# A change to a kernel

A Trainium2 kernel in Tile for eight cores. Each change is traced through the code before it is run; then its result is given, and at the end why.

## The inputs

From the reference program:

~~~python
D_MODEL = 1024
BATCH = 1
SEQ = 256
DEPTH = 1
ATTN_HEADS = 8
ATTN_WIDTH = D_MODEL // 2
ATTN_HEAD_DIM = ATTN_WIDTH // ATTN_HEADS
MLSTM_HEADS = 4
MLSTM_WIDTH = D_MODEL - ATTN_WIDTH
MLSTM_HEAD_DIM = MLSTM_WIDTH // MLSTM_HEADS
IN_COLS = 3 * ATTN_WIDTH + 2 * MLSTM_WIDTH
CONV_WIDTH = 4
MLSTM_CHUNK = 64
MOBA_BLOCK = 256
MOBA_TOPK = 3
MOBA_QCHUNK = 32
D_FF = ((8 * D_MODEL // 3 + 127) // 128) * 128
N_MOD = 9
EPS = 1e-6
kernel_name = 'hymba_moba_mlstm_macaron_adaln'
_first_inputs = setup_float32
_narrow_inputs = setup_float32
~~~

The reference program's inputs, by name, type and shape, before any split over the cores:

~~~text
x: bfloat16 [1, 256, 1024]
c: bfloat16 [1, 1024]
w_ada: bfloat16 [1, 1024, 9216]
b_ada: bfloat16 [1, 9216]
ffn1_norm: bfloat16 [1, 1024]
ffn1_w_gate: bfloat16 [1, 1024, 2816]
ffn1_w_up: bfloat16 [1, 1024, 2816]
ffn1_w_down: bfloat16 [1, 2816, 1024]
mix_norm: bfloat16 [1, 1024]
w_in: bfloat16 [1, 1024, 2560]
conv_w: bfloat16 [1, 4, 512]
conv_b: bfloat16 [1, 512]
w_q_m: bfloat16 [1, 4, 128, 128]
w_k_m: bfloat16 [1, 4, 128, 128]
w_v_m: bfloat16 [1, 4, 128, 128]
w_if: bfloat16 [1, 1536, 8]
b_if: bfloat16 [1, 8]
mlstm_norm: bfloat16 [1, 512]
mlstm_skip: bfloat16 [1, 512]
attn_norm: bfloat16 [1, 512]
w_out: bfloat16 [1, 1024, 1024]
ffn2_norm: bfloat16 [1, 1024]
ffn2_w_gate: bfloat16 [1, 1024, 2816]
ffn2_w_up: bfloat16 [1, 1024, 2816]
ffn2_w_down: bfloat16 [1, 2816, 1024]
final_norm: bfloat16 [1024]
~~~

## The kernel

This version passes the check below. Parts that the changes do not touch are left out, as marked.

~~~python
from concourse import bass, mybir
BF = mybir.dt.bfloat16
FH = mybir.dt.float16
F32 = mybir.dt.float32
I32 = mybir.dt.int32
AF = mybir.ActivationFunctionType
ALU = mybir.AluOpType
AX = mybir.AxisListType
ET = mybir.EngineType
ALL = ("core_a", "core_b", "hbm")
HEAD = ("core_a", "core_b")
EPS = 1e-6
PIECES = ((0, 4), (4, 6), (6, 8))
def input_shard_spec():
    return {
        "c": (None, ALL),
        "w_ada": (None, ALL, None),
        "ffn1_w_gate": (None, None, ALL),
        "ffn1_w_up": (None, None, ALL),
        "ffn1_w_down": (None, ALL, None),
        "ffn2_w_gate": (None, None, ALL),
        "ffn2_w_up": (None, None, ALL),
# ... lines 23 to 32 left out
def kernel(tc, ins, outs):
    nc = tc.nc
    G = [list(range(8))]
    V, S, PE, GP, SP = nc.vector, nc.scalar, nc.tensor, nc.gpsimd, nc.sync
    def after(dma, ev):
        tc.add_manual_dep(dma.ins, ev.ins.name, mybir.DependencyInfo(mybir.DependencyClass.Sync, mybir.DependencyReason.DATA), reason="load order")
# ... lines 39 to 41 left out
    ):
        def ps(name):
            return pa.tile([128, 512], F32, name=name, tag="a")
        def pst(name, dt=BF):
            return pa.tile([128, 1024], dt, name=name, tag="a")
        def T(name, shape, dt=F32):
            return sb.tile(list(shape), dt, name=name)
# ... lines 49 to 51 left out
        ag4 = T("ag4", [128, 8, 32])
        r1 = [T(f"r1{i}", [128, 8, 32 * (b - a)], BF) for i, (a, b) in enumerate(PIECES)]
        h2a = [T(f"h2{h}", [128, 8, 128], FH) for h in "ab"]
        gr = T("gr", [128, 8, 4])
        mixar = T("mixar", [128, 4, 32], BF)
        mixmr = T("mixmr", [128, 8, 32], BF)
        h3a = [T(f"h3{h}", [128, 8, 128], BF) for h in "ab"]
        r2 = [T(f"r2{i}", [128, 8, 32 * (b - a)], BF) for i, (a, b) in enumerate(PIECES)]
# ... lines 60 to 65 left out
        wg1, wu1, wg2, wu2 = (T(n, [128, 8, 352], BF) for n in ("wg1", "wu1", "wg2", "wu2"))
        wd1, wd2 = (T(n, [128, 3, 1024], BF) for n in ("wd1", "wd2"))
        win = T("win", [128, 8, 448], BF)
        woa = T("woa", [128, 4, 1024], BF)
# ... lines 70 to 79 left out
        ):
            sems = dict(zip([id(t) for t in shared], cc.sems))
            def exchange(dst, src, repeat=None, rearrange=None, sizes=None):
                kw = dict(repeat=repeat) if repeat else dict(rearrange=rearrange)
                s = sems[id(dst)]
                n = cc.remote_dma_broadcast_einops(dst[:], src, remote_sem=s, sizes=sizes, **kw)
                cc.wait_inc(s, n, acquire=[dst[:]])
            def allgather(dst, src):
                exchange(dst, src, repeat="R p f -> S p R f")
            def alltoall(dst, src):
                exchange(dst, src, rearrange="R p S f -> S p R f")
            x2d = ins["x"][0]
            wa = ins["w_ada"][0]
            def ld(dst, src, ev=None, eng=SP):
                d = eng.dma_start(out=dst, in_=src)
                if ev is not None:
                    after(d, ev)
                return d
            def kp(src):
                return src.rearrange("(k p) f -> p k f", p=128)
            def ld_ada(c0, c1, ev=None):
                ld(ada[:, c0 * 128:c1 * 128], wa[:, c0 * 128:c1 * 128], ev)
            def ld_down(dst, src, ev=None):
                ld(dst[:, 0:2, :], kp(src[0][0:256, :]), ev)
                ld(dst[0:96, 2, :], src[0][256:352, :], ev)
# ... lines 105 to 152 left out
            def warm(n):
                p = ps("warm")
                for _ in range(n):
                    PE.matmul(p[:, 0:256], lhsT=dummy[:, 0:128], rhs=dummy[:], start=True, stop=True)
            def rsqrt(nm, src, scale, shape):
                x, y = T(nm + "x", shape), T(nm + "y", shape)
                S.activation(x[:], src, AF.Ln, scale=scale, bias=epst[0:shape[0], :])
                S.activation(y[:], x[:], AF.Exp, scale=-0.5)
                return y
            mods = T("mods", [128, 72])
            cons = T("cons", [128, 104])
            def ada_piece(c0, c1, dst, nm, copy):
                p = ps(nm + "p")
                n = c1 - c0
                for j in range(n):
                    PE.matmul(p[:, j:j + 1], lhsT=ada[:, (c0 + j) * 128:(c0 + j + 1) * 128], rhs=ct[:], start=True, stop=True)
                snd = T(nm + "s", [128, n])
                e = copy(snd[:], p[:, 0:n])
                allgather(dst, snd[:])
                return e
            def ada_sum(c0, c1, src, nm):
                t = T(nm + "t", [128, c1 - c0])
                V.tensor_reduce(t[:], src[:].rearrange("p r c -> p c r"), axis=AX.X, op=ALU.add)
                V.tensor_tensor(mods[:, c0:c1], t[:], cons[:, c0:c1], ALU.add)
            def norm_scale(nm, sc_col, norm_col):
                t = T(nm, [128, 8])
                V.scalar_tensor_tensor(t[:], in0=mods[:, sc_col:sc_col + 8], scalar=1.0, in1=cons[:, norm_col:norm_col + 8], op0=ALU.add, op1=ALU.mult)
                return t
# ... lines 181 to 201 left out
            dg1 = T("dg1", [128, 2, 128], FH)
            xT = [ps(f"xT{i}") for i in range(4)]
            ada_sum(0, 16, ag1, "ad1")
            A1 = norm_scale("A1", 8, 72)
            for t in range(2):
                V.tensor_scalar(dg1[:, t, :], identh[:], rst[:, t:t + 1], None, op0=ALU.mult)
            for k in range(8):
                for t in range(2):
                    c0 = (k % 2) * 256 + t * 128
# ... lines 211 to 215 left out
            for j, n in enumerate(("w_q_m", "w_k_m", "w_v_m")):
                ld(wqkv[:, j, :], ins[n][0, 0])
            ld(wif[:], ins["w_if"][0].rearrange("(w p) g -> p w g", p=128))
            ld(wg2[:], kp(ins["ffn2_w_gate"][0]))
            ld(bif[:], ins["b_if"][0:1, :])
            ld(rows2[0:4, :], ins["conv_w"][0])
            ld(rows2[4:5, :], ins["conv_b"][0:1, :])
            ld(rows2[5:6, :], ins["mlstm_skip"][0:1, :])
            ld(rows2[6:7, :], ins["mlstm_norm"][0:1, :])
            ld(an[:], ins["attn_norm"][0].rearrange("(q c) -> q c", c=4))
            ld(win[:, :, 0:128], wi[:, :, bass.ds(1536 + (pid // 2) * 128, 128)])
            h1 = T("h1", [128, 8, 256], FH)
            KORD = (0, 2, 1, 3, 4, 6, 5, 7)
            for k in KORD:
# ... lines 230 to 232 left out
                else:
                    V.tensor_scalar(h1[:, k, :], src, A1[:, k:k + 1], mods[:, k:k + 1], op0=ALU.mult, op1=ALU.add)
            FT = ((0, 128), (128, 128), (256, 96))
            def ffn(nm, rhs, kord, wg, wu, wd, gcol, recv, pre=None, mid=None):
                act = T(nm + "act", [128, 3, 256], BF)
                sg = T(nm + "sg", [128, 3, 256])
                pg = [ps(nm + "pg") for _ in FT]
                for i, (f0, fs) in enumerate(FT):
                    for n, k in enumerate(kord):
                        PE.matmul(pg[i][0:fs, 0:256], lhsT=wg[:, k, f0:f0 + fs], rhs=rhs(k), start=n == 0, stop=n == 7)
                    S.activation(sg[0:fs, i, :], pg[i][0:fs, 0:256], AF.Silu)
                    if i == 0 and pre:
                        pre()
                S.preload_act_table_set("natural_log_exp_and_others")
                hg = T(nm + "hg", [128, 8])
                for i, (f0, fs) in enumerate(FT):
                    pu = ps(nm + "pu")
                    for n, k in enumerate(kord):
                        PE.matmul(pu[0:fs, 0:256], lhsT=wu[:, k, f0:f0 + fs], rhs=rhs(k), start=n == 0, stop=n == 7)
                    V.tensor_tensor(act[0:fs, i, :], sg[0:fs, i, :], pu[0:fs, 0:256], ALU.mult)
                    if i == 0 and mid:
                        mid()
                    if i == 1:
                        V.tensor_scalar(hg[:], mods[:, gcol:gcol + 8], 1.0, 0.5, op0=ALU.add, op1=ALU.mult)
                part = [T(f"{nm}part{i}", [128, 8, 32 * (b - a)], BF) for i, (a, b) in enumerate(PIECES)]
                pd = {}
                def down(d, i):
                    f0, fs = FT[i]
                    if d not in pd:
                        pd[d] = ps(nm + "pd")
                    PE.matmul(pd[d][:, 0:256], lhsT=wd[0:fs, i, d * 128:(d + 1) * 128], rhs=act[0:fs, i, :], start=i == 0, stop=i == 2)
                for d in range(3):
                    down(d, 0)
                    down(d, 1)
                for d in range(3):
                    down(d, 2)
                for q, (a, b) in enumerate(PIECES):
                    for d in range(a, b):
                        if d >= 3:
                            for i in range(3):
                                down(d, i)
                        o = part[q][:, :, (d - a) * 32:(d - a) * 32 + 32]
                        pv = pd[d][:, 0:256].rearrange("p (s t) -> p s t", s=8)
                        if d % 2:
                            e = V.tensor_scalar(o, pv, hg[:, d:d + 1], None, op0=ALU.mult)
                        else:
                            e = S.activation(o, pv, AF.Copy, scale=hg[:, d:d + 1])
                    alltoall(recv[q], part[q][:])
                return e
            def recv_sum(nm, recv, residual):
                p = ps(nm + "pr")
                w = recv.shape[2]
                residual(p)
                for r in range(8):
                    PE.matmul(p[:, 0:w], lhsT=ident[:], rhs=recv[:, r, :], start=False, stop=r == 7, skip_group_check=True)
                return p
            def b3(ap, n=4):
                return ap.unsqueeze(2).to_broadcast([128, n, 32])
            def r3(t):
                return t[:].unsqueeze(1).to_broadcast([128, 4, 32])
            def k3(ap):
                return ap.rearrange("p (k t) -> p k t", t=32)
            class Norm:
                def __init__(self, nm):
                    self.nm = nm
                    self.sq = T(nm + "sq", [128, 256], BF)
                    self.u = [T(f"{nm}u{h}", [128, 128]) for h in "ab"]
                    self.p = ps(nm + "ss")
                def square(self, src, a, b):
                    S.activation(self.sq[:, a * 32:b * 32], src, AF.Square)
                def sum(self, a, b):
                    for k in range(a, b):
                        PE.matmul(self.p[:, 0:32], lhsT=onesb[:], rhs=self.sq[:, k * 32:(k + 1) * 32], start=k == 0, stop=k == 7)
                def scale(self, src, A, a, b):
                    c = (a % 4) * 32
                    V.tensor_tensor(k3(self.u[a // 4][:, c:c + 32 * (b - a)]), k3(src), b3(A[:, a:b], b - a), ALU.mult)
                def finish(self):
                    self.r = rsqrt(self.nm, self.p[:, 0:32], 1.0 / 1024, [128, 32])
            def norm_send(n, shcol, dst, dt):
                n.finish()
                S.preload_act_table_set("silu_and_others")
                for h in range(2):
                    V.tensor_tensor(k3(n.u[h][:]), k3(n.u[h][:]), r3(n.r), ALU.mult)
                for h in range(2):
                    o = T(f"{n.nm}h{h}", [128, 128], dt)
                    e = V.tensor_tensor(k3(o[:]), k3(n.u[h][:]), b3(mods[:, shcol + h * 4:shcol + h * 4 + 4]), ALU.add)
                    allgather(dst[h], o[:])
                return e
            vec = T("vec", [128, 7])
# ... lines 322 to 331 left out
            def f1_pre():
                ada_piece(16, 24, ag2, "ad2", V.tensor_copy)
            def f1_mid():
                ada_sum(16, 24, ag2, "ad2")
            ev2 = ffn("f1", lambda k: h1[:, k, :], KORD, wg1, wu1, wd1, 16, r1, f1_pre, f1_mid)
            def ld_win(c0, n, off, ev):
                ld(win[:, :, c0:c0 + n], wi[:, :, bass.ds(off, n)], ev)
            ld_win(320, 128, 2048 + (pid // 2) * 128, ev2)
            ld_win(128, 64, pid * 64, ev2)
            ld_win(192, 64, 1024 + pid * 64, ev2)
            ada_piece(24, 40, ag3, "ad3", V.tensor_copy)
            tp, tp2 = pst("prep"), pst("prep2")
            for j in range(3):
# ... lines 345 to 358 left out
                def add_x(p):
                    for k in range(a, b):
                        PE.matmul(p[:, (k - a) * 32:(k - a) * 32 + 32], lhsT=xown[:, k * 128:(k + 1) * 128], rhs=ident[0:32, 0:32], start=k == a, stop=False, skip_group_check=True)
# ... lines 362 to 364 left out
                if q:
                    n2.sum(*PIECES[q - 1])
            n2.sum(*PIECES[-1])
            ev3 = norm_send(n2, 24, h2a, FH)
            ld_win(256, 64, 512 + pid * 64, ev3)
            ld(woa[:], ins["w_out"][0][0:512, :].rearrange("(q c) f -> q c f", c=4), ev3)
            pw = ps("pwc")
            PE.matmul(pw[:, 0:16], lhsT=wT[:, 0, :], rhs=wif16[:, 0, :], start=True, stop=False)
            PE.matmul(pw[:, 0:16], lhsT=wT[:, 1, :], rhs=wif16[:, 1, :], start=False, stop=True)
            PE.matmul(pw[:, 16:32], lhsT=wT[:, 2, :], rhs=wif16[:, 2, :], start=True, stop=True)
            PE.matmul(pw[:, 32:48], lhsT=onesb[0:1, :], rhs=b16[:], start=True, stop=True)
            S.copy(wgate[:], pw[:, 0:32])
            S.copy(bgate[:], pw[:, 32:48])
            for q, (a, b) in enumerate(PIECES):
                S.copy(x1[:, a * 32:b * 32], x1p[q])
            for j in range(4):
                V.tensor_scalar(diag[:, j, :], ident[:], vec[:, j:j + 1], None, op0=ALU.mult)
            warm(16)
            def h2(k):
                return h2a[k // 4][:, :, (k % 4) * 32:(k % 4) * 32 + 32]
            def proj(p, c0, n):
                for k in range(8):
                    PE.matmul(p[0:n, 0:256], lhsT=win[:, k, c0:c0 + n], rhs=h2(k), start=k == 0, stop=k == 7)
            def proj_k(p, c0, n, ks):
                for k in ks:
                    PE.matmul(p[0:n, 0:256], lhsT=win[:, k, c0:c0 + n], rhs=h2(k), start=k == 0, stop=k == 7)
            p_x, p_z, p_c, p_g, p_qv = (ps(n) for n in ("p_x", "p_z", "p_c", "p_g", "p_qv"))
            proj(p_x, 0, 128)
            V.tensor_copy(xm[:, 4:260], p_x[:, 0:256])
            proj_k(p_z, 320, 128, range(0, 5))
            for j in range(4):
                PE.matmul(p_c[:, 0:256], lhsT=diag[:, j, :], rhs=xm[:, 1 + j:257 + j], start=j == 0, stop=j == 3)
            xc = T("xc", [128, 256], BF)
            S.activation(xc[:], p_c[:, 0:256], AF.Silu, bias=vec[:, 4:5])
            for t in range(2):
                PE.matmul(p_g[:, t * 16:(t + 1) * 16], lhsT=xm[:, 4 + t * 128:132 + t * 128], rhs=wgate[:, 16:32], start=t == 0, stop=False, skip_group_check=True)
            proj_k(p_z, 320, 128, range(5, 8))
            zs = T("zs", [128, 256])
            S.activation(zs[:], p_z[:, 0:256], AF.Silu)
            S.preload_act_table_set("natural_log_exp_and_others")
            proj_k(p_qv, 128, 128, range(0, 1))
            for t in range(2):
                PE.matmul(p_g[:, t * 16:(t + 1) * 16], lhsT=xc[:, t * 128:(t + 1) * 128], rhs=wgate[:, 0:16], start=False, stop=t == 1, skip_group_check=True)
            gs = T("gs", [128, 8, 4])
            ev4 = V.tensor_tensor(gs[:].rearrange("p s (t g) -> p t s g", t=2), p_g[:, 0:32].rearrange("p (t s g) -> p t s g", t=2, s=8), bgate[:].rearrange("p (s g) -> p s g", g=2).unsqueeze(1).to_broadcast([128, 2, 8, 2]), ALU.add)
            alltoall(gr, gs[:])
            proj_k(p_qv, 128, 128, range(1, 8))
            qv = T("qv", [128, 256], BF)
            V.tensor_copy(qv[:], p_qv[:, 0:256])
            ld_ada(40, 72, ev4)
            ld(wom[:], kp(ins["w_out"][0][512:1024, :]), ev4)
            zn = T("zn", [128, 256], BF)
            zsn = T("zsn", [128, 256], BF)
            V.scalar_tensor_tensor(zn[:], in0=xc[:], scalar=vec[:, 5:6], in1=zs[:], op0=ALU.mult, op1=ALU.mult)
            V.tensor_scalar(zsn[:], zs[:], vec[:, 6:7], None, op0=ALU.mult)
            p_k = ps("p_k")
            proj(p_k, 256, 64)
            kT = T("kT", [64, 256], BF)
            V.tensor_copy(kT[:], p_k[0:64, 0:256])
            p_m = ps("p_m")
            PE.matmul(p_m[:, 0:256], lhsT=wqkv[:, 0, :], rhs=xc[:], start=True, stop=True)
            PE.matmul(p_m[:, 256:512], lhsT=wqkv[:, 1, :], rhs=xc[:], start=True, stop=True)
            qm = T("qm", [128, 256], BF)
            km = T("km", [128, 256], BF)
            p_vm = ps("p_vm")
            for t in range(2):
                PE.matmul(p_vm[:, t * 128:(t + 1) * 128], lhsT=xm[:, 4 + t * 128:132 + t * 128], rhs=wqkv[:, 2, :], start=True, stop=True)
            p_W = ps("p_W")
            PE.matmul(p_W[:, 0:384], lhsT=ident[:], rhs=maskT[:], start=True, stop=False, skip_group_check=True)
            tv = pst("vT")
            for t in range(2):
                PE.transpose(tv[:, t * 64:(t + 1) * 64], qv[64:128, t * 128:(t + 1) * 128], ident[64:128, 64:128])
            v = T("v", [128, 2, 64], BF)
            p_s = [ps("p_s0"), ps("p_s1")]
            for t in range(2):
                n = 128 * (t + 1)
                PE.matmul(p_s[t][:, 0:n], lhsT=ident[:], rhs=mask[:, 256 - n:256], start=True, stop=False)
                PE.matmul(p_s[t][:, 0:n], lhsT=qv[0:64, t * 128:(t + 1) * 128], rhs=kT[:, 0:n], start=False, stop=True)
            g4 = T("g4", [128, 2, 2])
            mn, ab, el, acol = (T(n, [128, 2]) for n in ("mn", "ab", "el", "acol"))
            mnh, mnl, elh, ell, ih = (T(n, [128, 2], FH) for n in ("mnh", "mnl", "elh", "ell", "ih"))
            V.tensor_reduce(g4[:].rearrange("p a b -> p (a b)"), gr[:].rearrange("p (r d) f -> p d f r", d=2)[:, 0], axis=AX.X, op=ALU.add)
            fcol, icol = g4[:, :, 1], g4[:, :, 0]
            S.activation(ab[:], fcol, AF.Abs)
            S.activation(ab[:], ab[:], AF.Exp, scale=-1.0)
            S.activation(elh[:], ab[:], AF.Ln, bias=1.0)
            S.activation(el[:], ab[:], AF.Ln, bias=1.0)
            S.activation(km[:], p_m[:, 256:512], AF.Copy, scale=128.0 ** -0.5)
            S.copy(qm[:], p_m[:, 0:256])
            S.copy(vm[:, :, 0:128], p_vm[:, 0:256].rearrange("p (a b) -> p a b", a=2))
            S.copy(v[:].rearrange("p a b -> p (a b)"), tv[:, 0:128])
            V.tensor_scalar(mnh[:], fcol, 0.0, None, op0=ALU.min)
            V.tensor_copy(ih[:], icol)
            V.scalar_tensor_tensor(mnl[:], in0=fcol, scalar=0.0, in1=mnh[:], op0=ALU.min, op1=ALU.subtract)
            mx = T("mx", [128, 2])
            rsum = T("rsum", [128, 2])
            prob = T("prob", [128, 2, 256], BF)
            V.tensor_reduce(mx[:, 0:1], p_s[0][:, 0:128], axis=AX.X, op=ALU.max)
            V.tensor_scalar(mx[:, 0:1], mx[:, 0:1], -0.125, None, op0=ALU.mult)
            S.activation(prob[:, 0, 0:128], p_s[0][:, 0:128], AF.Exp, scale=0.125, bias=mx[:, 0:1], accum_out=rsum[:, 0:1])
            V.tensor_tensor(ell[:], el[:], elh[:], ALU.subtract)
            p_r = ps("p_r")
            p_F = ps("p_F")
            def row(lhsT, rhs, start, stop):
                PE.matmul(p_r[0:1, 0:256], lhsT=lhsT[:, 0:1], rhs=rhs[:, 0:256], start=start, stop=False, skip_group_check=True)
                PE.matmul(p_r[0:1, 128:256], lhsT=lhsT[:, 1:2], rhs=rhs[:, 0:128], start=False, stop=stop, skip_group_check=True)
            def col(m, rhs, start, stop):
                PE.matmul(p_F[:, 0:2], lhsT=m[:, 0:128], rhs=rhs[:], start=start, stop=False, skip_group_check=True)
                PE.matmul(p_F[:, 1:2], lhsT=m[:, 128:256], rhs=rhs[:, 0:1], start=False, stop=stop, skip_group_check=True)
            row(mnh, ntrib, True, False)
            for t in range(2):
                PE.matmul(p_r[0:1, t * 128:t * 128 + 128], lhsT=ih[:, t:t + 1], rhs=ident[:], start=False, stop=False, skip_group_check=True)
            row(elh, trib, False, True)
            p_ms = ps("p_ms")
            PE.matmul(p_ms[:, 0:256], lhsT=km[:, 0:128], rhs=qm[:], start=True, stop=True)
            PE.matmul(p_ms[:, 256:384], lhsT=km[:, 128:256], rhs=qm[:, 128:256], start=True, stop=True)
            col(trib, mnh, True, False)
            col(trib, mnl, False, False)
            col(ntrib, elh, False, False)
            col(ntrib, ell, False, True)
# ... lines 485 to 487 left out
            mrow = T("mrow", [1, 256], BF)
            V.tensor_tensor_scan(mrow[:], p_r[0:1, 0:256], zrow[:], 0.0, ALU.max, ALU.max)
            V.tensor_tensor(acol[:], icol, p_F[:, 0:2], ALU.subtract)
            V.tensor_reduce(mx[:, 1:2], p_s[1][:, 0:256], axis=AX.X, op=ALU.max)
            V.tensor_scalar(mx[:, 1:2], mx[:, 1:2], -0.125, None, op0=ALU.mult)
            PE.matmul(p_W[:, 0:256], lhsT=nonesb[:], rhs=mrow[:], start=False, stop=False, skip_group_check=True)
            PE.matmul(p_W[:, 256:384], lhsT=nonesb[:], rhs=mrow[:, 128:256], start=False, stop=True, skip_group_check=True)
            for t in range(2):
                PE.matmul(p_F[:, t:t + 1], lhsT=mrow[:, t * 128:t * 128 + 128], rhs=onesb[0:1, 0:1], start=False, stop=True, skip_group_check=True)
            W = T("W", [128, 384])
            em2 = T("em2", [128, 2])
            S.activation(W[:, 0:256], p_W[:, 0:256], AF.Exp, bias=acol[:, 0:1])
            S.activation(W[:, 256:384], p_W[:, 256:384], AF.Exp, bias=acol[:, 1:2])
            S.activation(prob[:, 1, 0:256], p_s[1][:, 0:256], AF.Exp, scale=0.125, bias=mx[:, 1:2], accum_out=rsum[:, 1:2])
            S.activation(em2[:], p_F[:, 0:2], AF.Exp, scale=-2.0)
            zsT = T("zsT", [128, 2, 128], BF)
            V.tensor_copy(zsT[:].rearrange("p a b -> p (a b)"), tz[:, 0:256])
            sT = T("sT", [128, 384], BF)
            V.tensor_tensor(sT[:, 0:256], p_ms[:, 0:256], W[:, 0:256], ALU.mult)
# ... lines 507 to 521 left out
            p_o = ps("p_o")
            PE.matmul(p_o[0:64, 0:256], lhsT=v[:, 0, :], rhs=prT[:, 0:256], start=True, stop=False)
            PE.matmul(p_o[0:64, 128:256], lhsT=v[:, 1, :], rhs=prT[:, 256:384], start=False, stop=True)
            mixa = T("mixa", [64, 256], BF)
            ev6 = S.copy(mixa[:], p_o[0:64, 0:256])
            exchange(mixar, mixa[:].rearrange("p (s t) -> p s t", s=8), rearrange="R (p c) S f -> S (R p) c f", sizes=dict(c=4))
            st6, mv, d2 = T("st6", [128, 2, 6]), T("mv", [128, 2, 2]), T("d2", [128, 2])
            for t in range(2):
# ... lines 530 to 536 left out
            numc = T("numc", [128, 2, 128])
            for t in range(2):
                V.tensor_scalar(numc[:, t, :], p_n[t][:, 0:128], mv[:, t, 0:1], None, op0=ALU.subtract)
            ada_piece(40, 72, ag4, "ad4", S.copy)
            hn = T("hn", [128, 2, 128], BF)
            mixm = T("mixm", [128, 256], BF)
            tpn = [ps("hnT0"), ps("hnT1")]
            for t in range(2):
                PE.matmul(tpn[t][:, 0:128], lhsT=ident[:], rhs=zn[:, t * 128:t * 128 + 128], start=True, stop=False)
            for t in range(2):
                V.scalar_tensor_tensor(hn[:, t, :], in0=numc[:, t, :], scalar=rl[:, t:t + 1], in1=zsT[:, t, :], op0=ALU.mult, op1=ALU.mult)
                PE.matmul(tpn[t][:, 0:128], lhsT=hn[:, t, :], rhs=ident[:], start=False, stop=True)
            V.tensor_copy(mixm[:, 0:128], tpn[0][:, 0:128])
            ev5 = S.copy(mixm[:, 128:256], tpn[1][:, 0:128])
            oan = T("oan", [128, 4, 32], BF)
            V.tensor_tensor(oan[:], mixar[:], an[:].unsqueeze(2).to_broadcast([128, 4, 32]), ALU.mult)
            sqa = T("sqa", [128, 128], BF)
            S.activation(k3(sqa[:]), mixar[:], AF.Square)
            alltoall(mixmr, mixm[:].rearrange("p (s t) -> p s t", s=8))
            ld(wu2[:], kp(ins["ffn2_w_up"][0]), ev5)
            p_a, p_wa = ps("p_a"), ps("p_wa")
            def wa(d):
                for c in range(4):
                    PE.matmul(p_wa[:, d * 32:d * 32 + 32], lhsT=woa[:, c, d * 128:(d + 1) * 128], rhs=oan[:, c, :], start=c == 0, stop=c == 3)
            for d in range(2):
                wa(d)
            for c in range(4):
                PE.matmul(p_a[:, 0:32], lhsT=onesb[:], rhs=sqa[:, c * 32:(c + 1) * 32], start=c == 0, stop=c == 3)
            for d in range(2, 8):
                wa(d)
            ra = rsqrt("na", p_a[:, 0:32], 1.0 / 512, [128, 32])
            ada_sum(40, 72, ag4, "ad4")
            A3 = norm_scale("A3", 56, 88)
            g2p = T("g2p", [128, 8])
            V.tensor_scalar(g2p[:], mods[:, 40:48], 1.0, None, op0=ALU.add)
            pre = T("pre", [128, 256])
            x2 = T("x2", [128, 256])
            sl = [slice(0, 128), slice(128, 256)]
            def pre_ops(h):
                p = pre[:, sl[h]]
                return (
                    lambda: V.tensor_tensor(k3(p), k3(p_wa[:, sl[h]]), r3(ra), ALU.mult),
                    lambda: V.tensor_tensor(k3(p), k3(p), b3(g2p[:, 4 * h:4 * h + 4]), ALU.mult),
                    lambda: V.tensor_tensor(p, p, x1[:, sl[h]], ALU.add),
                )
            for pair in zip(pre_ops(0), pre_ops(1)):
                for f in pair:
                    f()
            n3 = Norm("n3")
            p_wm = [ps("p_wm0"), ps("p_wm1")]
            for h in range(2):
                for d in range(4 * h, 4 * h + 4):
                    c = (d % 4) * 32
                    for r in range(4):
                        PE.matmul(p_wm[h][:, c:c + 32], lhsT=wom[:, r, d * 128:(d + 1) * 128], rhs=mixmr[:, 2 * r, :], start=r == 0, stop=r == 3)
            for h in range(2):
                V.tensor_tensor(k3(x2[:, sl[h]]), k3(p_wm[h][:, 0:128]), b3(g2p[:, h * 4:h * 4 + 4]), ALU.mult)
            for h in range(2):
                V.tensor_tensor(x2[:, sl[h]], x2[:, sl[h]], pre[:, sl[h]], ALU.add)
                n3.square(x2[:, sl[h]], 4 * h, 4 * h + 4)
            n3.sum(0, 4)
            n3.sum(4, 8)
            for h in range(2):
                n3.scale(x2[:, sl[h]], A3, 4 * h, 4 * h + 4)
            ev7 = norm_send(n3, 48, h3a, BF)
            ld_down(wd2, ins["ffn2_w_down"], ev7)
            warm(16)
            ffn("f2", lambda k: h3a[k // 4][:, :, (k % 4) * 32:(k % 4) * 32 + 32], range(8), wg2, wu2, wd2, 64, r2)
            sq = T("sq", [128, 256], BF)
            u = T("u", [128, 256], BF)
            p_t = ps("p_t")
            tp = [pst("yTa"), pst("yTb")]
            def fin_sum(a, b):
                for k in range(a, b):
                    PE.matmul(p_t[0:32, 0:1], lhsT=sq[:, k * 32:(k + 1) * 32], rhs=onesb[:, 0:1], start=k == 0, stop=k == 7)
            def fin_tr(a, b):
                for k in range(a, b):
                    PE.transpose(tp[k // 4][0:32, (k % 4) * 128:(k % 4) * 128 + 128], u[:, k * 32:(k + 1) * 32], ident[:])
# ... lines 615 to 642 left out
~~~

## The check

Each version is built for the chip and then run in the instruction-level simulator with its race detector on. The run must end, and the outputs must be finite and agree with the reference within bounds. A version can fail by a data race, a semaphore race, a deadlock, NaN or inf, wrong values, a read of memory that it has not written, or a refusal by the build. The simulator fills memory that was never written with NaN and refuses most reads of bytes that still belong to an earlier tile. Tile gives a tile its slot at its first write; tiles of one tag take their slots in the order in which the code first writes them, while other ready work may be reordered; a deadlock over slots is found when the kernel is built.

## Change 1, to the kernel above

~~~diff
--- before.py
+++ after.py
@@ -202,9 +202,9 @@
             dg1 = T("dg1", [128, 2, 128], FH)
             xT = [ps(f"xT{i}") for i in range(4)]
             ada_sum(0, 16, ag1, "ad1")
+            V.tensor_scalar(dg1[:, 0, :], identh[:], rst[:, 0:1], None, op0=ALU.mult)
+            V.tensor_scalar(dg1[:, 1, :], identh[:], rst[:, 1:2], None, op0=ALU.mult)
             A1 = norm_scale("A1", 8, 72)
-            for t in range(2):
-                V.tensor_scalar(dg1[:, t, :], identh[:], rst[:, t:t + 1], None, op0=ALU.mult)
             for k in range(8):
                 for t in range(2):
                     c0 = (k % 2) * 256 + t * 128
@@ -216,14 +216,17 @@
             for j, n in enumerate(("w_q_m", "w_k_m", "w_v_m")):
                 ld(wqkv[:, j, :], ins[n][0, 0])
             ld(wif[:], ins["w_if"][0].rearrange("(w p) g -> p w g", p=128))
-            ld(wg2[:], kp(ins["ffn2_w_gate"][0]))
             ld(bif[:], ins["b_if"][0:1, :])
             ld(rows2[0:4, :], ins["conv_w"][0])
             ld(rows2[4:5, :], ins["conv_b"][0:1, :])
             ld(rows2[5:6, :], ins["mlstm_skip"][0:1, :])
             ld(rows2[6:7, :], ins["mlstm_norm"][0:1, :])
             ld(an[:], ins["attn_norm"][0].rearrange("(q c) -> q c", c=4))
-            ld(win[:, :, 0:128], wi[:, :, bass.ds(1536 + (pid // 2) * 128, 128)])
+            def ld_win(c0, n, off, ev=None):
+                ld(win[:, :, c0:c0 + n], wi[:, :, bass.ds(off, n)], ev)
+            ld_win(0, 128, 1536 + (pid // 2) * 128)
+            ld_win(128, 64, pid * 64)
+            ld_win(192, 64, 1024 + pid * 64)
             h1 = T("h1", [128, 8, 256], FH)
             KORD = (0, 2, 1, 3, 4, 6, 5, 7)
             for k in KORD:
@@ -233,15 +236,18 @@
                 else:
                     V.tensor_scalar(h1[:, k, :], src, A1[:, k:k + 1], mods[:, k:k + 1], op0=ALU.mult, op1=ALU.add)
             FT = ((0, 128), (128, 128), (256, 96))
-            def ffn(nm, rhs, kord, wg, wu, wd, gcol, recv, pre=None, mid=None):
+            def ffn(nm, rhs, kord, wg, wu, wd, gcol, recv, pre=None, mid=None, bias=None):
                 act = T(nm + "act", [128, 3, 256], BF)
                 sg = T(nm + "sg", [128, 3, 256])
                 pg = [ps(nm + "pg") for _ in FT]
                 for i, (f0, fs) in enumerate(FT):
                     for n, k in enumerate(kord):
                         PE.matmul(pg[i][0:fs, 0:256], lhsT=wg[:, k, f0:f0 + fs], rhs=rhs(k), start=n == 0, stop=n == 7)
-                    S.activation(sg[0:fs, i, :], pg[i][0:fs, 0:256], AF.Silu)
-                    if i == 0 and pre:
+                    if bias is None:
+                        S.activation(sg[0:fs, i, :], pg[i][0:fs, 0:256], AF.Silu)
+                    else:
+                        S.activation(sg[0:fs, i, :], pg[i][0:fs, 0:256], AF.Silu, bias=bias[0:fs, i:i + 1])
+                    if i == 1 and pre:
                         pre()
                 S.preload_act_table_set("natural_log_exp_and_others")
                 hg = T(nm + "hg", [128, 8])
@@ -249,7 +255,10 @@
                     pu = ps(nm + "pu")
                     for n, k in enumerate(kord):
                         PE.matmul(pu[0:fs, 0:256], lhsT=wu[:, k, f0:f0 + fs], rhs=rhs(k), start=n == 0, stop=n == 7)
-                    V.tensor_tensor(act[0:fs, i, :], sg[0:fs, i, :], pu[0:fs, 0:256], ALU.mult)
+                    if bias is None:
+                        V.tensor_tensor(act[0:fs, i, :], sg[0:fs, i, :], pu[0:fs, 0:256], ALU.mult)
+                    else:
+                        V.scalar_tensor_tensor(act[0:fs, i, :], in0=pu[0:fs, 0:256], scalar=bias[0:fs, 3 + i:4 + i], in1=sg[0:fs, i, :], op0=ALU.add, op1=ALU.mult)
                     if i == 0 and mid:
                         mid()
                     if i == 1:
@@ -308,14 +317,12 @@
                     V.tensor_tensor(k3(self.u[a // 4][:, c:c + 32 * (b - a)]), k3(src), b3(A[:, a:b], b - a), ALU.mult)
                 def finish(self):
                     self.r = rsqrt(self.nm, self.p[:, 0:32], 1.0 / 1024, [128, 32])
-            def norm_send(n, shcol, dst, dt):
+            def norm_send(n, dst, dt):
                 n.finish()
                 S.preload_act_table_set("silu_and_others")
                 for h in range(2):
-                    V.tensor_tensor(k3(n.u[h][:]), k3(n.u[h][:]), r3(n.r), ALU.mult)
-                for h in range(2):
                     o = T(f"{n.nm}h{h}", [128, 128], dt)
-                    e = V.tensor_tensor(k3(o[:]), k3(n.u[h][:]), b3(mods[:, shcol + h * 4:shcol + h * 4 + 4]), ALU.add)
+                    e = V.tensor_tensor(k3(o[:]), k3(n.u[h][:]), r3(n.r), ALU.mult)
                     allgather(dst[h], o[:])
                 return e
             vec = T("vec", [128, 7])
@@ -334,11 +341,8 @@
             def f1_mid():
                 ada_sum(16, 24, ag2, "ad2")
             ev2 = ffn("f1", lambda k: h1[:, k, :], KORD, wg1, wu1, wd1, 16, r1, f1_pre, f1_mid)
-            def ld_win(c0, n, off, ev):
-                ld(win[:, :, c0:c0 + n], wi[:, :, bass.ds(off, n)], ev)
             ld_win(320, 128, 2048 + (pid // 2) * 128, ev2)
-            ld_win(128, 64, pid * 64, ev2)
-            ld_win(192, 64, 1024 + pid * 64, ev2)
+            ld_win(256, 64, 512 + pid * 64, ev2)
             ada_piece(24, 40, ag3, "ad3", V.tensor_copy)
             tp, tp2 = pst("prep"), pst("prep2")
             for j in range(3):
@@ -365,15 +369,21 @@
                 if q:
                     n2.sum(*PIECES[q - 1])
             n2.sum(*PIECES[-1])
-            ev3 = norm_send(n2, 24, h2a, FH)
-            ld_win(256, 64, 512 + pid * 64, ev3)
+            ev3 = norm_send(n2, h2a, FH)
             ld(woa[:], ins["w_out"][0][0:512, :].rearrange("(q c) f -> q c f", c=4), ev3)
+            ld(wg2[:, 0:4], kp(ins["ffn2_w_gate"][0])[:, 0:4], ev3)
             pw = ps("pwc")
             PE.matmul(pw[:, 0:16], lhsT=wT[:, 0, :], rhs=wif16[:, 0, :], start=True, stop=False)
             PE.matmul(pw[:, 0:16], lhsT=wT[:, 1, :], rhs=wif16[:, 1, :], start=False, stop=True)
             PE.matmul(pw[:, 16:32], lhsT=wT[:, 2, :], rhs=wif16[:, 2, :], start=True, stop=True)
             PE.matmul(pw[:, 32:48], lhsT=onesb[0:1, :], rhs=b16[:], start=True, stop=True)
+            sh2, bsh = T("sh2", [128, 8], FH), T("bsh", [128, 4])
+            V.tensor_copy(sh2[:], mods[:, 24:32])
+            for j, (c0, n) in enumerate(((0, 128), (320, 128), (128, 128), (256, 64))):
+                for k in range(8):
+                    PE.matmul(pw[0:n, 48 + j:49 + j], lhsT=win[:, k, c0:c0 + n], rhs=sh2[:, k:k + 1], start=k == 0, stop=k == 7)
             S.copy(wgate[:], pw[:, 0:32])
+            S.copy(bsh[:], pw[:, 48:52])
             S.copy(bgate[:], pw[:, 32:48])
             for q, (a, b) in enumerate(PIECES):
                 S.copy(x1[:, a * 32:b * 32], x1p[q])
@@ -382,66 +392,47 @@
             warm(16)
             def h2(k):
                 return h2a[k // 4][:, :, (k % 4) * 32:(k % 4) * 32 + 32]
-            def proj(p, c0, n):
-                for k in range(8):
-                    PE.matmul(p[0:n, 0:256], lhsT=win[:, k, c0:c0 + n], rhs=h2(k), start=k == 0, stop=k == 7)
-            def proj_k(p, c0, n, ks):
+            def proj(p, c0, n, ks=range(8)):
                 for k in ks:
                     PE.matmul(p[0:n, 0:256], lhsT=win[:, k, c0:c0 + n], rhs=h2(k), start=k == 0, stop=k == 7)
             p_x, p_z, p_c, p_g, p_qv = (ps(n) for n in ("p_x", "p_z", "p_c", "p_g", "p_qv"))
             proj(p_x, 0, 128)
-            V.tensor_copy(xm[:, 4:260], p_x[:, 0:256])
-            proj_k(p_z, 320, 128, range(0, 5))
+            V.tensor_scalar(xm[:, 4:260], p_x[:, 0:256], bsh[:, 0:1], None, op0=ALU.add)
+            proj(p_z, 320, 128, range(0, 5))
             for j in range(4):
                 PE.matmul(p_c[:, 0:256], lhsT=diag[:, j, :], rhs=xm[:, 1 + j:257 + j], start=j == 0, stop=j == 3)
             xc = T("xc", [128, 256], BF)
             S.activation(xc[:], p_c[:, 0:256], AF.Silu, bias=vec[:, 4:5])
             for t in range(2):
                 PE.matmul(p_g[:, t * 16:(t + 1) * 16], lhsT=xm[:, 4 + t * 128:132 + t * 128], rhs=wgate[:, 16:32], start=t == 0, stop=False, skip_group_check=True)
-            proj_k(p_z, 320, 128, range(5, 8))
+            proj(p_z, 320, 128, range(5, 8))
             zs = T("zs", [128, 256])
-            S.activation(zs[:], p_z[:, 0:256], AF.Silu)
+            S.activation(zs[:], p_z[:, 0:256], AF.Silu, bias=bsh[:, 1:2])
             S.preload_act_table_set("natural_log_exp_and_others")
-            proj_k(p_qv, 128, 128, range(0, 1))
+            proj(p_qv, 128, 128, range(0, 1))
             for t in range(2):
                 PE.matmul(p_g[:, t * 16:(t + 1) * 16], lhsT=xc[:, t * 128:(t + 1) * 128], rhs=wgate[:, 0:16], start=False, stop=t == 1, skip_group_check=True)
             gs = T("gs", [128, 8, 4])
             ev4 = V.tensor_tensor(gs[:].rearrange("p s (t g) -> p t s g", t=2), p_g[:, 0:32].rearrange("p (t s g) -> p t s g", t=2, s=8), bgate[:].rearrange("p (s g) -> p s g", g=2).unsqueeze(1).to_broadcast([128, 2, 8, 2]), ALU.add)
             alltoall(gr, gs[:])
-            proj_k(p_qv, 128, 128, range(1, 8))
+            proj(p_qv, 128, 128, range(1, 8))
             qv = T("qv", [128, 256], BF)
-            V.tensor_copy(qv[:], p_qv[:, 0:256])
+            V.tensor_scalar(qv[:], p_qv[:, 0:256], bsh[:, 2:3], None, op0=ALU.add)
             ld_ada(40, 72, ev4)
             ld(wom[:], kp(ins["w_out"][0][512:1024, :]), ev4)
-            zn = T("zn", [128, 256], BF)
-            zsn = T("zsn", [128, 256], BF)
-            V.scalar_tensor_tensor(zn[:], in0=xc[:], scalar=vec[:, 5:6], in1=zs[:], op0=ALU.mult, op1=ALU.mult)
-            V.tensor_scalar(zsn[:], zs[:], vec[:, 6:7], None, op0=ALU.mult)
-            p_k = ps("p_k")
+            ld(wg2[:, 4:8], kp(ins["ffn2_w_gate"][0])[:, 4:8], ev4)
+            p_k, p_m, p_vm, p_W = ps("p_k"), ps("p_m"), ps("p_vm"), ps("p_W")
             proj(p_k, 256, 64)
-            kT = T("kT", [64, 256], BF)
-            V.tensor_copy(kT[:], p_k[0:64, 0:256])
-            p_m = ps("p_m")
             PE.matmul(p_m[:, 0:256], lhsT=wqkv[:, 0, :], rhs=xc[:], start=True, stop=True)
             PE.matmul(p_m[:, 256:512], lhsT=wqkv[:, 1, :], rhs=xc[:], start=True, stop=True)
-            qm = T("qm", [128, 256], BF)
-            km = T("km", [128, 256], BF)
-            p_vm = ps("p_vm")
             for t in range(2):
                 PE.matmul(p_vm[:, t * 128:(t + 1) * 128], lhsT=xm[:, 4 + t * 128:132 + t * 128], rhs=wqkv[:, 2, :], start=True, stop=True)
-            p_W = ps("p_W")
             PE.matmul(p_W[:, 0:384], lhsT=ident[:], rhs=maskT[:], start=True, stop=False, skip_group_check=True)
             tv = pst("vT")
             for t in range(2):
                 PE.transpose(tv[:, t * 64:(t + 1) * 64], qv[64:128, t * 128:(t + 1) * 128], ident[64:128, 64:128])
-            v = T("v", [128, 2, 64], BF)
-            p_s = [ps("p_s0"), ps("p_s1")]
-            for t in range(2):
-                n = 128 * (t + 1)
-                PE.matmul(p_s[t][:, 0:n], lhsT=ident[:], rhs=mask[:, 256 - n:256], start=True, stop=False)
-                PE.matmul(p_s[t][:, 0:n], lhsT=qv[0:64, t * 128:(t + 1) * 128], rhs=kT[:, 0:n], start=False, stop=True)
             g4 = T("g4", [128, 2, 2])
-            mn, ab, el, acol = (T(n, [128, 2]) for n in ("mn", "ab", "el", "acol"))
+            ab, el, acol = (T(n, [128, 2]) for n in ("ab", "el", "acol"))
             mnh, mnl, elh, ell, ih = (T(n, [128, 2], FH) for n in ("mnh", "mnl", "elh", "ell", "ih"))
             V.tensor_reduce(g4[:].rearrange("p a b -> p (a b)"), gr[:].rearrange("p (r d) f -> p d f r", d=2)[:, 0], axis=AX.X, op=ALU.add)
             fcol, icol = g4[:, :, 1], g4[:, :, 0]
@@ -449,35 +440,50 @@
             S.activation(ab[:], ab[:], AF.Exp, scale=-1.0)
             S.activation(elh[:], ab[:], AF.Ln, bias=1.0)
             S.activation(el[:], ab[:], AF.Ln, bias=1.0)
+            V.tensor_scalar(mnh[:], fcol, 0.0, None, op0=ALU.min)
+            V.tensor_copy(ih[:], icol)
+            kT = T("kT", [64, 256], BF)
+            V.tensor_scalar(kT[:], p_k[0:64, 0:256], bsh[0:64, 3:4], None, op0=ALU.add)
+            qm, km = T("qm", [128, 256], BF), T("km", [128, 256], BF)
             S.activation(km[:], p_m[:, 256:512], AF.Copy, scale=128.0 ** -0.5)
             S.copy(qm[:], p_m[:, 0:256])
             S.copy(vm[:, :, 0:128], p_vm[:, 0:256].rearrange("p (a b) -> p a b", a=2))
-            S.copy(v[:].rearrange("p a b -> p (a b)"), tv[:, 0:128])
-            V.tensor_scalar(mnh[:], fcol, 0.0, None, op0=ALU.min)
-            V.tensor_copy(ih[:], icol)
+            zn, zsn = T("zn", [128, 256], BF), T("zsn", [128, 256], BF)
+            V.scalar_tensor_tensor(zn[:], in0=xc[:], scalar=vec[:, 5:6], in1=zs[:], op0=ALU.mult, op1=ALU.mult)
+            V.tensor_scalar(zsn[:], zs[:], vec[:, 6:7], None, op0=ALU.mult)
             V.scalar_tensor_tensor(mnl[:], in0=fcol, scalar=0.0, in1=mnh[:], op0=ALU.min, op1=ALU.subtract)
-            mx = T("mx", [128, 2])
-            rsum = T("rsum", [128, 2])
-            prob = T("prob", [128, 2, 256], BF)
-            V.tensor_reduce(mx[:, 0:1], p_s[0][:, 0:128], axis=AX.X, op=ALU.max)
-            V.tensor_scalar(mx[:, 0:1], mx[:, 0:1], -0.125, None, op0=ALU.mult)
-            S.activation(prob[:, 0, 0:128], p_s[0][:, 0:128], AF.Exp, scale=0.125, bias=mx[:, 0:1], accum_out=rsum[:, 0:1])
-            V.tensor_tensor(ell[:], el[:], elh[:], ALU.subtract)
-            p_r = ps("p_r")
-            p_F = ps("p_F")
+            p_r, p_F = ps("p_r"), ps("p_F")
+            p_s = [ps("p_s0"), ps("p_s1")]
             def row(lhsT, rhs, start, stop):
                 PE.matmul(p_r[0:1, 0:256], lhsT=lhsT[:, 0:1], rhs=rhs[:, 0:256], start=start, stop=False, skip_group_check=True)
                 PE.matmul(p_r[0:1, 128:256], lhsT=lhsT[:, 1:2], rhs=rhs[:, 0:128], start=False, stop=stop, skip_group_check=True)
             def col(m, rhs, start, stop):
                 PE.matmul(p_F[:, 0:2], lhsT=m[:, 0:128], rhs=rhs[:], start=start, stop=False, skip_group_check=True)
                 PE.matmul(p_F[:, 1:2], lhsT=m[:, 128:256], rhs=rhs[:, 0:1], start=False, stop=stop, skip_group_check=True)
+            def score(t):
+                n = 128 * (t + 1)
+                PE.matmul(p_s[t][:, 0:n], lhsT=ident[:], rhs=mask[:, 256 - n:256], start=True, stop=False)
+                PE.matmul(p_s[t][:, 0:n], lhsT=qv[0:64, t * 128:(t + 1) * 128], rhs=kT[:, 0:n], start=False, stop=True)
+            mx, rsum = T("mx", [128, 2]), T("rsum", [128, 2])
+            prob = T("prob", [128, 2, 256], BF)
+            def row_max(t):
+                V.tensor_reduce(mx[:, t:t + 1], p_s[t][:, 0:128 * (t + 1)], axis=AX.X, op=ALU.max)
+                V.tensor_scalar(mx[:, t:t + 1], mx[:, t:t + 1], -0.125, None, op0=ALU.mult)
+            def softmax_exp(t):
+                n = 128 * (t + 1)
+                S.activation(prob[:, t, 0:n], p_s[t][:, 0:n], AF.Exp, scale=0.125, bias=mx[:, t:t + 1], accum_out=rsum[:, t:t + 1])
             row(mnh, ntrib, True, False)
             for t in range(2):
                 PE.matmul(p_r[0:1, t * 128:t * 128 + 128], lhsT=ih[:, t:t + 1], rhs=ident[:], start=False, stop=False, skip_group_check=True)
+            score(0)
+            row_max(0)
+            softmax_exp(0)
             row(elh, trib, False, True)
+            score(1)
             p_ms = ps("p_ms")
             PE.matmul(p_ms[:, 0:256], lhsT=km[:, 0:128], rhs=qm[:], start=True, stop=True)
             PE.matmul(p_ms[:, 256:384], lhsT=km[:, 128:256], rhs=qm[:, 128:256], start=True, stop=True)
+            V.tensor_tensor(ell[:], el[:], elh[:], ALU.subtract)
             col(trib, mnh, True, False)
             col(trib, mnl, False, False)
             col(ntrib, elh, False, False)
@@ -488,18 +494,19 @@
             mrow = T("mrow", [1, 256], BF)
             V.tensor_tensor_scan(mrow[:], p_r[0:1, 0:256], zrow[:], 0.0, ALU.max, ALU.max)
             V.tensor_tensor(acol[:], icol, p_F[:, 0:2], ALU.subtract)
-            V.tensor_reduce(mx[:, 1:2], p_s[1][:, 0:256], axis=AX.X, op=ALU.max)
-            V.tensor_scalar(mx[:, 1:2], mx[:, 1:2], -0.125, None, op0=ALU.mult)
+            row_max(1)
             PE.matmul(p_W[:, 0:256], lhsT=nonesb[:], rhs=mrow[:], start=False, stop=False, skip_group_check=True)
             PE.matmul(p_W[:, 256:384], lhsT=nonesb[:], rhs=mrow[:, 128:256], start=False, stop=True, skip_group_check=True)
             for t in range(2):
                 PE.matmul(p_F[:, t:t + 1], lhsT=mrow[:, t * 128:t * 128 + 128], rhs=onesb[0:1, 0:1], start=False, stop=True, skip_group_check=True)
-            W = T("W", [128, 384])
-            em2 = T("em2", [128, 2])
+            W, em2 = T("W", [128, 384]), T("em2", [128, 2])
             S.activation(W[:, 0:256], p_W[:, 0:256], AF.Exp, bias=acol[:, 0:1])
             S.activation(W[:, 256:384], p_W[:, 256:384], AF.Exp, bias=acol[:, 1:2])
-            S.activation(prob[:, 1, 0:256], p_s[1][:, 0:256], AF.Exp, scale=0.125, bias=mx[:, 1:2], accum_out=rsum[:, 1:2])
+            softmax_exp(1)
             S.activation(em2[:], p_F[:, 0:2], AF.Exp, scale=-2.0)
+            v = T("v", [128, 2, 64], BF)
+            S.copy(v[:].rearrange("p a b -> p (a b)"), tv[:, 0:128])
+            ada_piece(40, 72, ag4, "ad4", S.copy)
             zsT = T("zsT", [128, 2, 128], BF)
             V.tensor_copy(zsT[:].rearrange("p a b -> p (a b)"), tz[:, 0:256])
             sT = T("sT", [128, 384], BF)
@@ -523,7 +530,7 @@
             PE.matmul(p_o[0:64, 0:256], lhsT=v[:, 0, :], rhs=prT[:, 0:256], start=True, stop=False)
             PE.matmul(p_o[0:64, 128:256], lhsT=v[:, 1, :], rhs=prT[:, 256:384], start=False, stop=True)
             mixa = T("mixa", [64, 256], BF)
-            ev6 = S.copy(mixa[:], p_o[0:64, 0:256])
+            S.copy(mixa[:], p_o[0:64, 0:256])
             exchange(mixar, mixa[:].rearrange("p (s t) -> p s t", s=8), rearrange="R (p c) S f -> S (R p) c f", sizes=dict(c=4))
             st6, mv, d2 = T("st6", [128, 2, 6]), T("mv", [128, 2, 2]), T("d2", [128, 2])
             for t in range(2):
@@ -537,7 +544,6 @@
             numc = T("numc", [128, 2, 128])
             for t in range(2):
                 V.tensor_scalar(numc[:, t, :], p_n[t][:, 0:128], mv[:, t, 0:1], None, op0=ALU.subtract)
-            ada_piece(40, 72, ag4, "ad4", S.copy)
             hn = T("hn", [128, 2, 128], BF)
             mixm = T("mixm", [128, 256], BF)
             tpn = [ps("hnT0"), ps("hnT1")]
@@ -546,42 +552,48 @@
             for t in range(2):
                 V.scalar_tensor_tensor(hn[:, t, :], in0=numc[:, t, :], scalar=rl[:, t:t + 1], in1=zsT[:, t, :], op0=ALU.mult, op1=ALU.mult)
                 PE.matmul(tpn[t][:, 0:128], lhsT=hn[:, t, :], rhs=ident[:], start=False, stop=True)
+            ada_sum(40, 72, ag4, "ad4")
             V.tensor_copy(mixm[:, 0:128], tpn[0][:, 0:128])
             ev5 = S.copy(mixm[:, 128:256], tpn[1][:, 0:128])
+            alltoall(mixmr, mixm[:].rearrange("p (s t) -> p s t", s=8))
+            ld(wu2[:], kp(ins["ffn2_w_up"][0]), ev5)
             oan = T("oan", [128, 4, 32], BF)
             V.tensor_tensor(oan[:], mixar[:], an[:].unsqueeze(2).to_broadcast([128, 4, 32]), ALU.mult)
             sqa = T("sqa", [128, 128], BF)
             S.activation(k3(sqa[:]), mixar[:], AF.Square)
-            alltoall(mixmr, mixm[:].rearrange("p (s t) -> p s t", s=8))
-            ld(wu2[:], kp(ins["ffn2_w_up"][0]), ev5)
-            p_a, p_wa = ps("p_a"), ps("p_wa")
+            A3 = norm_scale("A3", 56, 88)
+            g2p = T("g2p", [128, 8])
+            V.tensor_scalar(g2p[:], mods[:, 40:48], 1.0, None, op0=ALU.add)
+            sh3 = T("sh3", [128, 8], BF)
+            V.tensor_copy(sh3[:], mods[:, 48:56])
+            p_a = ps("p_a")
+            p_wa = [ps("p_wa0"), ps("p_wa1")]
+            pre, x2 = T("pre", [128, 256]), T("x2", [128, 256])
+            sl = [slice(0, 128), slice(128, 256)]
             def wa(d):
                 for c in range(4):
-                    PE.matmul(p_wa[:, d * 32:d * 32 + 32], lhsT=woa[:, c, d * 128:(d + 1) * 128], rhs=oan[:, c, :], start=c == 0, stop=c == 3)
-            for d in range(2):
+                    PE.matmul(p_wa[d // 4][:, (d % 4) * 32:(d % 4) * 32 + 32], lhsT=woa[:, c, d * 128:(d + 1) * 128], rhs=oan[:, c, :], start=c == 0, stop=c == 3)
+            def scaled(d):
+                S.activation(pre[:, d * 32:(d + 1) * 32], p_wa[d // 4][:, (d % 4) * 32:(d % 4) * 32 + 32], AF.Copy, scale=g2p[:, d:d + 1])
+            for d in range(4):
                 wa(d)
             for c in range(4):
                 PE.matmul(p_a[:, 0:32], lhsT=onesb[:], rhs=sqa[:, c * 32:(c + 1) * 32], start=c == 0, stop=c == 3)
-            for d in range(2, 8):
+            for d in range(4, 8):
                 wa(d)
             ra = rsqrt("na", p_a[:, 0:32], 1.0 / 512, [128, 32])
-            ada_sum(40, 72, ag4, "ad4")
-            A3 = norm_scale("A3", 56, 88)
-            g2p = T("g2p", [128, 8])
-            V.tensor_scalar(g2p[:], mods[:, 40:48], 1.0, None, op0=ALU.add)
-            pre = T("pre", [128, 256])
-            x2 = T("x2", [128, 256])
-            sl = [slice(0, 128), slice(128, 256)]
-            def pre_ops(h):
-                p = pre[:, sl[h]]
-                return (
-                    lambda: V.tensor_tensor(k3(p), k3(p_wa[:, sl[h]]), r3(ra), ALU.mult),
-                    lambda: V.tensor_tensor(k3(p), k3(p), b3(g2p[:, 4 * h:4 * h + 4]), ALU.mult),
-                    lambda: V.tensor_tensor(p, p, x1[:, sl[h]], ALU.add),
-                )
-            for pair in zip(pre_ops(0), pre_ops(1)):
-                for f in pair:
-                    f()
+            for d in range(8):
+                scaled(d)
+            for h in range(2):
+                V.tensor_tensor(k3(pre[:, sl[h]]), k3(pre[:, sl[h]]), r3(ra), ALU.mult)
+            for h in range(2):
+                V.tensor_tensor(pre[:, sl[h]], pre[:, sl[h]], x1[:, sl[h]], ALU.add)
+            fbp = ps("fbp")
+            def shift_bias(w, o):
+                for i, (f0, fs) in enumerate(FT):
+                    for k in range(8):
+                        PE.matmul(fbp[0:fs, o + i:o + i + 1], lhsT=w[:, k, f0:f0 + fs], rhs=sh3[:, k:k + 1], start=k == 0, stop=k == 7)
+            shift_bias(wg2, 0)
             n3 = Norm("n3")
             p_wm = [ps("p_wm0"), ps("p_wm1")]
             for h in range(2):
@@ -589,6 +601,7 @@
                     c = (d % 4) * 32
                     for r in range(4):
                         PE.matmul(p_wm[h][:, c:c + 32], lhsT=wom[:, r, d * 128:(d + 1) * 128], rhs=mixmr[:, 2 * r, :], start=r == 0, stop=r == 3)
+            warm(6)
             for h in range(2):
                 V.tensor_tensor(k3(x2[:, sl[h]]), k3(p_wm[h][:, 0:128]), b3(g2p[:, h * 4:h * 4 + 4]), ALU.mult)
             for h in range(2):
@@ -598,10 +611,14 @@
             n3.sum(4, 8)
             for h in range(2):
                 n3.scale(x2[:, sl[h]], A3, 4 * h, 4 * h + 4)
-            ev7 = norm_send(n3, 48, h3a, BF)
+            ev7 = norm_send(n3, h3a, BF)
+            shift_bias(wu2, 3)
+            fb = T("fb", [128, 6])
+            S.copy(fb[:, 0:3], fbp[:, 0:3])
+            S.copy(fb[:, 3:6], fbp[:, 3:6])
             ld_down(wd2, ins["ffn2_w_down"], ev7)
-            warm(16)
-            ffn("f2", lambda k: h3a[k // 4][:, :, (k % 4) * 32:(k % 4) * 32 + 32], range(8), wg2, wu2, wd2, 64, r2)
+            warm(10)
+            ffn("f2", lambda k: h3a[k // 4][:, :, (k % 4) * 32:(k % 4) * 32 + 32], range(8), wg2, wu2, wd2, 64, r2, bias=fb)
             sq = T("sq", [128, 256], BF)
             u = T("u", [128, 256], BF)
             p_t = ps("p_t")
~~~

### Trace

1. Hunks in order.
 - `dg1` scaling moves ahead of `norm_scale`.
 - The load of `wg2` leaves the early list, and `ld_win` gains a default `ev` and moves up.
 - `ffn` gains `bias`, and `pre()` moves to `i == 1`.
 - `norm_send` drops the shift add.
 - Window 256 of `win` loads after `ev2`.
 - `wg2` loads in two halves, after `ev3` and after `ev4`. New tiles `sh2` and `bsh`; `pw` columns 48:52 written and copied.
 - `p_x`, `p_z`, `p_qv`, `p_k` get biases from `bsh`.
 - The attention part is reordered over PSUM tag "a", and `ada_piece(40, 72…)` moves earlier.
 - `ada_sum(40, 72…)` moves ahead of the `mixm` copies. New `sh3`; `p_wa` becomes two tiles; `scaled` is new.
 - New `fbp` and `fb`; the warm counts change, and `ffn("f2"…)` takes `bias=fb`.

2. Hunk 1: does `dg1` lose an input? `identh` and `rst` are the operands it had, and `A1` does not touch `dg1`. It closes with the first use of `dg1`, still after both writes.

3. Loads. `ld_win(0, 128, …)`, `(128, 64, …)` and `(192, 64, …)` fill 0:256; after `ev2` come 320:448 and 256:320. All 448 columns of `win` are written before `proj`. `wg2[:, 0:4]` and `wg2[:, 4:8]` cover k = 0..7, and `shift_bias(wg2, 0)` reads them later in program order, so Tile tracks the dependence.

4. Algebra. Was `h = u*r + shift`; a product with W gives `W^T(u*r) + W^T shift`. `bsh` columns are x (0), z (320), q and v (128) and k (256), and these are added as `bsh[:, 0:1]`, `[:, 1:2]`, `[:, 2:3]` and `[0:64, 3:4]`. For the feed-forward, columns 0..2 are the gate and 3..5 the up part: `Silu(pg + b)` and `(pu + b) * sg`. The values agree where they are used.

5. `f1_pre` at `i == 1`: does the slot order change badly? First writes become pg0, pg1, ad2p, pg2. The copy out of ad2p depends only on its own matmuls, and each pg drains through its `Silu`. `f1_mid` follows in the up loop, after the send. No cycle arises.

6. `pw`, first trips. The `wgate` and `bgate` columns 0:48 are written by matmuls with 128 output rows (`onesb[0:1, :]` among them). Then the new loop:
 - j = 0: `pw[0:128, 48:49]`, k = 0..7, `start` at k = 0, `stop` at 7.
 - j = 1 (320, 128) and j = 2 (128, 128): `pw[0:128, 49:50]` and `pw[0:128, 50:51]`.
 - j = 3 (256, 64): n = 64, so `pw[0:64, 51:52]`.

 Does a `start` spoil earlier columns? The Trainium skill's PSUM page says a first matmul clears bits over the 2 KiB bank and the written quadrants, not data; each column's group is finished before the next opens. The stored sums stay.

7. The read of it is `S.copy(bsh[:], pw[:, 48:52])`, with 128 partitions by 4 columns. Who wrote `pw[64:128, 51]`? j = 3 stops at partition 63. Columns 0:48 and 48:51 do not include it. The lines from `pw = ps("pwc")` to the copy are printed without a gap, and none is a memset. So 64 words are read by ScalarE that this tile never wrote.

 Could the bits set on inactive partitions help? They are set for written quadrants only (0 and 1 here), and data are untouched anyway; partitions 64..127 lie in quadrants 2 and 3.

8. What do those bytes hold? Tag "a" slots are reused many times before `pw`: xT, pg, pu, pd and others were written through the same pool. The bytes either belong to an earlier tile or were never written, giving NaN. The consumer `bsh[0:64, 3:4]` uses only the written half, so the values of the output would not be damaged, but the copy itself reads all 128 partitions. The check refuses most reads of bytes still owned by an earlier tile. The older lines kept to the written rows, for instance `p_k[0:64, 0:256]` and `pg[i][0:fs, 0:256]`.

9. The same form in `fbp`. `FT[2]` is (256, 96), so `fbp[0:96, 2:3]` and `fbp[0:96, 5:6]` are written. `S.copy(fb[:, 0:3], fbp[:, 0:3])` and its twin read partitions 96..127 of columns 2 and 5. Those 64 words are unwritten by `fbp`. Later uses are `bias[0:fs, i:i + 1]`, again only the valid rows. This is a second instance, met later.

10. Slots in the reordered attention part. First writes run: p_k, p_m, p_vm, p_W, vT, p_r, p_s0, p_s1, p_ms, p_F. p_k, p_m and p_vm are drained by `kT`, `km`, `qm`, `vm`, none of which needs a later PSUM tile. p_s0 drains at `softmax_exp(0)`. Long-lived are p_W, vT, p_r, p_s1, p_ms and p_F: six, plus `tz`, whose allocation is in left-out lines. Seven of eight banks if the pool has them all; the pool line is left out. No waiting circle shows: `mrow` needs only p_r, and `ell` is produced before `col(ntrib, ell, …)`.

11. `ada_piece(40, 72…)` now follows `v`; its loads hang on `ev4`, and no core needs a peer's later send. `ada_sum(40, 72…)` sits after that send on every core, so VectorE's wait can be met. `g2p` and `sh3` read `mods[:, 40:48]` and `mods[:, 48:56]` after it.

12. `p_wa[d // 4][:, (d % 4) * 32:…]`: d = 0 goes to tile 0 columns 0:32, d = 3 to 96:128, d = 7 to tile 1 at 96:128. `scaled` covers all eight, and `pre` is then fully written. Peak tiles around `fbp`: fbp, n3ss, p_wm0, p_wm1, warm; the others drain on their own. `fbp` is held through `norm_send`, which needs no new bank.

13. Operands: per-partition `bias` and `scalar` operands are fp32 `[P, 1]` slices, and `scalar_tensor_tensor` has one PSUM input, `pu`. These are legal.

14. Weighing. No ordering or arithmetic fault was found in the printed lines. The certain fault is the copy of `pw[:, 48:52]`, which reads `pw[64:128, 51]` unwritten on any schedule; `fbp` repeats it. The doubt is whether the simulator tracks those bytes per partition, as their values never reach an output. The forecast is a refused read at the `bsh` copy.

Verdict before the run: it reads memory that it has not written, or goes out of bounds (chance of passing: 22 in 100).

### Result

The version read memory that it had not written, or went out of bounds.

~~~text
concourse.bass_interp.WorkerFailure: Worker process crashed during simulation: 1 (exit code 1), 2 (exit code 1), 3 (exit code 1), 4 (exit code 1), 5 (exit code 1), 6 (exit code 1), 7 (exit code 1), 8 (exit code 1)
Worker 1 raised RuntimeError: Attempt to read data for psum tensor pwc_575 (id: 32) accessed memory that's potentially conflicting with
- f1pd_455 (line 44, id: 24)
(The other workers' errors are in this exception's `raised`, and on stderr.)
~~~

## Trying a fix

Steps 7 and 8 found it. `pwc_575` is the tile `pw`, whose copy into `bsh` reads the unwritten `pw[64:128, 51]`; `f1pd_455` is an earlier `pd` tile of tag "a" that still owns bytes there. Step 9's copies of `fbp` need the same cut to written rows.

~~~diff
--- before.py
+++ after.py
@@ -384,5 +384,6 @@
                     PE.matmul(pw[0:n, 48 + j:49 + j], lhsT=win[:, k, c0:c0 + n], rhs=sh2[:, k:k + 1], start=k == 0, stop=k == 7)
             S.copy(wgate[:], pw[:, 0:32])
-            S.copy(bsh[:], pw[:, 48:52])
+            S.copy(bsh[:, 0:3], pw[:, 48:51])
+            S.copy(bsh[0:64, 3:4], pw[0:64, 51:52])
             S.copy(bgate[:], pw[:, 32:48])
             for q, (a, b) in enumerate(PIECES):
@@ -615,6 +616,7 @@
             shift_bias(wu2, 3)
             fb = T("fb", [128, 6])
-            S.copy(fb[:, 0:3], fbp[:, 0:3])
-            S.copy(fb[:, 3:6], fbp[:, 3:6])
+            for c in (0, 3):
+                S.copy(fb[:, c:c + 2], fbp[:, c:c + 2])
+                S.copy(fb[0:96, c + 2:c + 3], fbp[0:96, c + 2:c + 3])
             ld_down(wd2, ins["ffn2_w_down"], ev7)
             warm(10)
~~~

Each copy now reads only rows its matmuls wrote: 128 for `pw` columns 48:51, 64 for column 51, and 128 or 96 in `fbp`. The consumers stay within `bsh[0:64, 3:4]` and `bias[0:fs, …]`. No tile or semaphore slot is added, only three ScalarE copies. The remaining risk is a later fault that the first one hid, in the reordered attention part or in the lines left out; the printed lines show none. Chance of passing: 88 in 100.

The patched version passed the check.

The patched version passed, and the patch cures the fault: each copy out of `pw` and `fbp` stays on written rows, so no stale word is read. The result confirms both hunks together; no run tested the `fbp` hunk alone, and the patched version was not run on a chip. The biases that are used come out as before. Nothing of the change is given up, at the price of three more ScalarE copies, and the printed code shows no further place to mend.

## Why change 1 failed

The deciding rule, that most reads of bytes which still belong to an earlier tile are refused, is the checker's, and the run shows that it holds for part of a column. Before the change these lines were protected because `pw` held columns 0:48 alone, each written on 128 partitions.

On a chip only the checker objects: the Trainium skill's PSUM page says unwritten bytes keep old data that ScalarE can read.

The trace in hindsight. Steps 7 and 8 decided it, and they hold. The result settles the doubt of step 14, since the simulator does track those words by partition range. It also settles which of the two cases of step 8 applied: the bytes belonged to an earlier tile.

The second instance, in step 9, was not reached by the failing run; the patched version does not have it. Step 2 rested on left-out lines, as the use of `dg1` is not printed. Step 10 rested partly on them too, for `tz` and the pool, and said so.

To carry over. When several small matmul results with different row counts are packed as columns of one PSUM tile, check the partition range of every copy out against the rows each column was given, even if the extra rows are never used later.
